# A change to a kernel

A Trainium2 kernel in raw Bass. Each change is traced through the code before it is run; then its result is given, and at the end why.

## The inputs

From the reference program:

~~~python
D_MODEL = 1024
BATCH = 1
SEQ = 512
DEPTH = 1
DEC_BATCH = 8
DEC_SEQ = 8
PAST_LEN = 4096
PAGE_SIZE = 128
MIX_WIDTH = D_MODEL
POOL_CH = MIX_WIDTH // 2
CONV_CH = MIX_WIDTH - POOL_CH
POOL_WINDOWS = (2, 4, 8, 16)
N_POOL_GROUPS = len(POOL_WINDOWS)
POOL_GROUP = POOL_CH // N_POOL_GROUPS
POOL_BUF = max(POOL_WINDOWS) - 1
CONV_TAPS = 31
CONV_BUF = CONV_TAPS - 1
IN_COLS = POOL_CH + 2 * CONV_CH
N_EXPERTS = 32
TOP_K = 4
D_FF = D_MODEL
SWIGLU_LIMIT = 7.0
SWIGLU_ALPHA = 1.702
MOE_BLOCK = 128
RMS_EPS = 1e-5
LN_EPS = 1e-5
kernel_name = "hymba_pool_conformer_moe_step"
_drawn_inputs = setup_inputs
def setup_inputs(seed: int = 0) -> dict:
    key = jax.random.key(seed)
    ks = jax.random.split(key, 24)
    f = jnp.float32
    nrm = lambda k, shape, s: jax.random.normal(k, shape, f) * s
    return {
        "x_prompt": nrm(ks[0], (BATCH, SEQ, D_MODEL), 1.0),
        "x_sample": nrm(ks[1], (DEC_BATCH, DEC_SEQ, D_MODEL), 1.0),
        "state_pool": nrm(ks[2], (DEPTH, DEC_BATCH, POOL_BUF, POOL_CH), 1.0),
        "state_conv": nrm(ks[3], (DEPTH, DEC_BATCH, CONV_BUF, CONV_CH), 0.5),
        "g_mix": 1.0 + nrm(ks[4], (DEPTH, D_MODEL), 0.1),
        "w_in": nrm(ks[5], (DEPTH, D_MODEL, IN_COLS), D_MODEL ** -0.5),
        "pool_w": nrm(ks[6], (DEPTH, N_POOL_GROUPS, POOL_GROUP, POOL_GROUP), POOL_GROUP ** -0.5),
        "pool_scale": 1.0 + nrm(ks[7], (DEPTH, POOL_CH), 0.1),
        "conv_w": nrm(ks[8], (DEPTH, CONV_TAPS, CONV_CH), CONV_TAPS ** -0.5),
        "conv_b": nrm(ks[9], (DEPTH, CONV_CH), 0.01),
        "conv_ln_g": 1.0 + nrm(ks[10], (DEPTH, CONV_CH), 0.1),
        "conv_ln_b": nrm(ks[11], (DEPTH, CONV_CH), 0.01),
        "w_out": nrm(ks[12], (DEPTH, MIX_WIDTH, D_MODEL), MIX_WIDTH ** -0.5),
        "g_moe": 1.0 + nrm(ks[13], (DEPTH, D_MODEL), 0.1),
        "w_router": nrm(ks[14], (DEPTH, D_MODEL, N_EXPERTS), D_MODEL ** -0.5),
        "b_router": nrm(ks[15], (DEPTH, N_EXPERTS), 0.01),
        "w_gate_up": nrm(ks[16], (DEPTH, N_EXPERTS, D_MODEL, 2 * D_FF), D_MODEL ** -0.5),
        "b_gate_up": nrm(ks[17], (DEPTH, N_EXPERTS, 2 * D_FF), 0.01),
        "w_down": nrm(ks[18], (DEPTH, N_EXPERTS, D_FF, D_MODEL), D_FF ** -0.5),
        "b_down": nrm(ks[19], (DEPTH, N_EXPERTS, D_MODEL), 0.01),
        "g_final": 1.0 + nrm(ks[20], (D_MODEL,), 0.1),
    }
def setup_inputs(seed=0):
    import zlib
    import numpy as np
    out = dict(_drawn_inputs(seed))
    spreads = {}
    factors = {'conv_ln_b': 2.997, 'b_gate_up': 8.0, 'b_down': 8.0, 'b_router': 2.718}
    for name, (base, spread) in spreads.items():
        noise = np.random.default_rng([zlib.crc32(name.encode()), seed]).standard_normal(out[name].shape)
        drawn = base * np.exp(spread * noise) if base else spread * noise
        out[name] = __import__('jax').numpy.asarray(drawn.astype(out[name].dtype))
    for name, factor in factors.items():
        out[name] = (out[name] * factor).astype(out[name].dtype)
    return out
~~~

## The kernel

This version passes the check below. Parts that the changes do not touch are left out, as marked.

~~~python
from contextlib import ExitStack
import concourse.bass as bass
# ... lines 3 to 8 stand in the diff
ALU = mybir.AluOpType
ACT = mybir.ActivationFunctionType
AX = mybir.AxisListType
WINDOWS = (2, 4, 8, 16)
TOP_K = 4
RMS_EPS = 1e-5
LN_EPS = 1e-5
# ... lines 16 to 22 stand in the diff
                    w_gate_up, b_gate_up, w_down, b_down, g_final,
                    y_prompt, y_sample, pool_prompt, conv_prompt, pool_sample, conv_sample,
                    normed_dram, rows_dram):
    _, SEQ, D = x_prompt.shape
    NB, NT, _ = x_sample.shape
    NS = NB * NT
    T = SEQ + NS
    CH = pool_scale.shape[1]
    G = CH // P
    TAPS = conv_w.shape[1]
    PB, CB = state_pool.shape[2], state_conv.shape[2]
    E = w_router.shape[2]
    K = D // P
    FF = w_down.shape[2]
    KF = FF // P
    rows = [P] * (SEQ // P) + [NS]
    J = len(rows)
# ... lines 40 to 49 stand in the diff
            return ctx.enter_context(nc.sbuf_tensor(name, shape, dt))
        def sem(name):
            return ctx.enter_context(nc.semaphore(name))
# ... lines 53 to 90 stand in the diff
        cwT = sb("cwT", [P, G, TAPS])
        ident = sb("ident", [P, P])
        before = sb("before", [P, P], F16)
        ones = sb("ones", [P, P], F16)
# ... lines 95 to 101 stand in the diff
        mv = sb("mv", [P, J, 2])
        st = sb("st", [P, 6])
        lnr = sb("lnr", [P, 2, J])
        fix = sb("fix", [P, PB])
# ... lines 106 to 115 left out
        desti = sb("desti", [P, 3, J, TOP_K], I32)
        dmod = sb("dmod", [P, 2, J, TOP_K])
        nth = sb("nth", [P, TOP_K])
        none = sb("none", [P, COLS])
# ... lines 120 to 145 stand in the diff
        s_proj, s_sig, s_glu, s_u, s_convp, s_convs, s_z, s_pm, s_pool = (
            sem(n) for n in ("s_proj", "s_sig", "s_glu", "s_u", "s_convp", "s_convs", "s_z", "s_pm", "s_pool"))
        s_tail, s_tailev, s_cache, s_lnf, s_var, s_std, s_nrm, s_lnb, s_conv = (
            sem(n) for n in ("s_tail", "s_tailev", "s_cache", "s_lnf", "s_var", "s_std", "s_nrm", "s_lnb", "s_conv"))
# ... lines 150 to 158 stand in the diff
        s_comb, s_ss3, s_rs3, s_fin, s_out = (sem(n) for n in ("s_comb", "s_ss3", "s_rs3", "s_fin", "s_out"))
        s_L = sem("s_L")
        s_hrst = [sem(f"s_hrst{i}") for i in range(2)]
        s_tout = [sem(f"s_tout{i}") for i in range(2)]
        s_newest = sem("s_newest")
        s_row = sem("s_row")
# ... lines 165 to 181 stand in the diff
        def n_loops(eng):
            eng.wait_ge(s_tab, 2)
            return eng.value_load(nit_i[0:1, 1:2], min_val=E // 2 - 1, max_val=(E + MAX_OVER) // 2 - 1)
        def chunk_view(s, a):
            return ring[:, s, :].rearrange("p (a n) -> p a n", a=a)
        @block.sync
        def _(sp):
            for j in range(J):
                src = x_prompt[0, j * P:(j + 1) * P, :] if j < J - 1 else x_sample.rearrange("b t d -> (b t) d")
# ... lines 191 to 218 stand in the diff
            nit = n_loops(sp)
            with sp.Fori(0, nit) as it:
                e = [sp.value_load(blk_i[0:1, bass.ds(2 * it + n, 1)], min_val=0, max_val=E - 1) for n in (1, 2, 3)]
                for u in range(2):
# ... lines 223 to 229 stand in the diff
            for j in range(J):
                if j >= RING // 2:
                    sp.wait_ge(s_comb, TOP_K * (j - RING // 2 + 1))
                sp.dma_start(choices(j), rows_dram[j * P * TOP_K:(j * P + rows[j]) * TOP_K, :].rearrange("(p k) n -> p (k n)", k=TOP_K)
                             ).then_inc(s_gat[j], 16)
        @block.gpsimd
        def _(g):
# ... lines 237 to 256 left out
            def gather(n0, it):
                n = n0 + 2 * it
                b = n0 % 2
                g.wait_ge(s_idx, n + 1)
                if n0 >= 2:
                    g.wait_ge(s_txd, n - 1)
                g.sem_inc(s_issued, 1)
                g.indirect_dma_start(row_buf[b][:, :], None, normed_dram[:, :],
                                     bass.IndirectOffsetOnAxis(ap=idx_cur[b][:, 0:1], axis=0),
                                     bounds_check=T - 1, oob_is_err=False).then_inc(s_xg[b], 16)
            def scatter(i0, it):
                i, b = i0 + 2 * it, i0 % 2
                g.wait_ge(s_row, i + 1)
                g.wait_ge(s_y, i + 1)
                g.sem_inc(s_issued, 1)
                g.indirect_dma_start(rows_dram[:, :], bass.IndirectOffsetOnAxis(ap=row_cur[b][:, 0:1], axis=0),
                                     y_sb[b][:, :], None, bounds_check=TOP_K * T - 1, oob_is_err=False).then_inc(s_yst[b], 16)
            for n, (src, own, ready) in enumerate(((u_s, PB, s_u), (glu_s, CB, s_glu))):
                g.wait_ge(ready, 2 * G)
# ... lines 276 to 289 stand in the diff
            for n, (v, a) in enumerate(((g_mix, 8), (g_moe, 8), (pool_scale, 4), (conv_b, 4), (conv_ln_g, 4), (conv_ln_b, 4))):
                r = (0, 8, 16, 20, 24, 28)[n]
                act.dma_start(vec_rows[r:r + a, :], v[0].rearrange("(k p) -> k p", p=P)).then_inc(s_vec, 16)
            act.dma_start(cw_rows, conv_w[0]).then_inc(s_vec, 16)
            act.dma_start(sp_rows, state_pool[0].rearrange("b r c -> (b r) c")).then_inc(s_vec, 16)
            for a in range(2):
                act.dma_start(sc_rows[:, a, :], state_conv[0, a * NB // 2:(a + 1) * NB // 2].rearrange("b r c -> (b r) c")).then_inc(s_vec, 16)
# ... lines 297 to 304 stand in the diff
                return act.activation(out=s, in_=src, func=ACT.Square, accum_out=out)
# ... lines 306 to 312 stand in the diff
            act.wait_ge(s_rs, 1)
            for j in range(J):
                if j >= 2:
                    act.wait_ge(s_tx, 2 * (j - 1))
                act.activation(out=row_buf[j % 2][0:rows[j], :], in_=h[0:rows[j], j, :], func=ACT.Copy,
                               scale=ss[0:rows[j], 2, j:j + 1]).then_inc(s_xr, 1)
# ... lines 319 to 354 left out
            for j in range(J):
                act.wait_ge(s_lnb, j + 1)
                for c in range(G):
                    act.activation(out=yT[:, G + c, j * P:j * P + rows[j]], in_=ps[:, 4 + j % 2, c * P:c * P + rows[j]],
                                   func=ACT.Silu, scale=lng[:, c:c + 1], bias=lnb[:, c:c + 1]).then_inc(s_conv, 1)
# ... lines 360 to 414 stand in the diff
                               bias=eps[0:r, :]).then_inc(s_ss3, 1)
                act.wait_ge(s_fin, j + 1)
                dst = y_prompt[0, j * P:(j + 1) * P, :] if j < J - 1 else y_sample.rearrange("b t d -> (b t) d")
# ... lines 418 to 420 left out
        def _(dve):
            chain = [0]
            def link(ins):
                chain[0] += 1
                ins.then_inc(s_chain, 1)
                dve.wait_ge(s_chain, chain[0])
# ... lines 427 to 438 left out
            def scaled(out, half, gT, r):
                return dve.tensor_tensor(out, ps[:, half, :].rearrange("p (k t) -> p k t", k=HALF)[:, :, 0:r],
                                         gT[:, HALF * half:HALF * half + HALF].unsqueeze(2).to_broadcast([P, HALF, r]), ALU.mult)
# ... lines 442 to 495 left out
            for j in range(J):
                r, bank = rows[j], (0, 1, 2, 3, 6)[j]
                if j >= 2:
# ... lines 499 to 509 stand in the diff
                dve.tensor_tensor(L[0:r, j, :], ps[0:r, 4, j * E:(j + 1) * E], br[0:r, :], ALU.add).then_inc(s_L, 1)
# ... lines 511 to 514 left out
            for j in range(J):
# ... lines 516 to 528 stand in the diff
            for j in range(J):
                last = dve.tensor_tensor(oh[:, j], iota_s[:, 0:E].unsqueeze(1).to_broadcast([P, TOP_K, E]),
                                         idxf[:, j, :].unsqueeze(2).to_broadcast([P, TOP_K, E]), ALU.is_equal)
# ... lines 532 to 570 left out
            for j in range(J):
# ... lines 572 to 578 left out
                dve.tensor_scalar(inB[:, :, 0, :], inB[:, :, 0, :], tokid[:, j:j + 1], None, ALU.mult).then_inc(s_ab, 1)
            dve.tensor_copy(blk_e[:, 0:E], iota_s[:, 0:E])
            link(dve.tensor_tensor(cmp[:], iota_s[:, 0:COLS - E].unsqueeze(2).to_broadcast([P, COLS - E, E]),
# ... lines 582 to 588 stand in the diff
            dve.tensor_scalar(nit_i[:, 1:2], nit_i[:, 0:1], 1, None, ALU.arith_shift_right).then_inc(s_tab, 1)
            dve.wait_ge(s_inv, J)
            choice = ps[:, 4, J * E + COLS:J * E + 2 * COLS]
# ... lines 592 to 596 left out
            def tokens(i0, it):
                b = i0 % 2
                if i0 >= 2:
                    dve.wait_ge(s_xg[b], 16 * (i0 // 2) + 16 * it)
                dve.tensor_copy(idx_cur[b][:], slot_tok[:, bass.ds(i0 + 2 * it, 1)]).then_inc(s_idx, 1)
            def places(i0, it):
                b = i0 % 2
                if i0 >= 2:
                    dve.wait_ge(s_yst[b], 16 * (i0 // 2) + 16 * it)
# ... lines 606 to 654 stand in the diff
                for k in range(TOP_K):
                    n = j * TOP_K + k
# ... lines 657 to 667 left out
        def _(pe):
# ... lines 669 to 680 left out
            def turn(src, r, first, ready, done):
                for half in range(2):
                    if first is not None:
                        pe.wait_ge(ready, first + half)
                    for m in range(HALF):
                        k = HALF * half + m
                        last = pe.transpose(ps[:, half, m * P:m * P + r], src[0:r, k * P:(k + 1) * P], ident[0:r, 0:r])
                    last.then_inc(done, 1)
            for j in range(J):
                pe.wait_ge(s_xr, j + 1)
# ... lines 691 to 711 stand in the diff
                    last = pe.transpose(ps[0:r, bank, c * P:(c + 1) * P], src(c), ident[:])
                last.then_inc(s_tail, 1)
            tails_of(lambda c: u_p[:, c, PB + SEQ - PB:], PB, 0)
# ... lines 715 to 739 left out
            for j in range(J):
                r = rows[j]
                pe.wait_ge(s_nrm, j + 1)
                if j >= 2:
                    pe.wait_ge(s_conv, G * (j - 1))
# ... lines 745 to 752 stand in the diff
                if j >= 2:
# ... lines 754 to 760 stand in the diff
                r = rows[j]
                pe.wait_ge(s_hr, j + 1)
                turn(row_buf[j % 2], r, 2 * j - 1 if j else None, s_hnT, s_rt)
# ... lines 764 to 766 left out
                for k in range(K):
# ... lines 768 to 777 stand in the diff
            output(1)
            pe.wait_ge(s_conv, G * J)
            for j in range(J):
# ... lines 781 to 790 stand in the diff
                    pe.matmul(ps[:, 5, j * E:(j + 1) * E], lhsT=ones[:], rhs=mask[:, i, :], start=i == 0, stop=False)
                r = rows[j]
                pe.matmul(ps[:, 5, j * E:(j + 1) * E], lhsT=before[0:r, :], rhs=mask[0:r, j, :], start=j == 0, stop=True)
            for j in range(J):
                r = rows[j]
                last = pe.matmul(ps[:, 5, J * E:(J + 1) * E], lhsT=ones[0:r, :], rhs=mask[0:r, j, :], start=j == 0, stop=j == J - 1)
            last.then_inc(s_rank, 1)
            for j in range(J):
                r = rows[j]
                pe.wait_ge(s_ab, j + 1)
                for k in range(TOP_K):
                    last = pe.matmul(ps[:, 4, J * E:J * E + 2 * COLS], lhsT=inA[0:r, k, :], rhs=inB[0:r, k, :, :],
# ... lines 803 to 865 stand in the diff
            turn_x(2, 0)
            down(0, 0)
            turn_h(1, 0)
            nit = n_loops(pe)
            with pe.Fori(0, nit) as it:
                for u in range(2):
                    gate_up(2 + u, it)
# ... lines 873 to 879 stand in the diff
_OUTS = [(1, 512, 1024), (8, 8, 1024), (1, 1, 15, 512), (1, 1, 30, 512), (1, 8, 15, 512), (1, 8, 30, 512)]
# ... lines 881 to 891 left out
    for i, shape in enumerate(_OUTS):
# ... lines 893 to 898 left out
~~~

## The check

Each version is built for the chip and then run in the instruction-level simulator with its race detector on. The run must end, and the outputs must be finite and agree with the reference within bounds. A version can fail by a data race, a semaphore race, a deadlock, NaN or inf, wrong values, a read of memory that it has not written, or a refusal by the build. The simulator fills memory that was never written with NaN and refuses most reads of bytes that still belong to an earlier tile. The race detector takes semaphore waits and drains, with what follows from them, as order. Queue order serves between TensorE's matmuls and transposes, except in the row-tile case below; on another engine it does not order a compute instruction's write after an earlier compute instruction's read, whatever the distance. It also counts as data races, when nothing orders them, two engines on one PSUM bank and 32-partition quadrant, reads included; two matmuls from different row tiles of one tiling mode into one bank and quadrant; and two Pool instructions in which different Q7 cores both read or both write the same 16 partitions, the cores being counted from each operand's start partition. A wait on an engine's compute instruction covers its earlier compute instructions. Most reads of SBUF or PSUM bytes last written under another tensor's name are refused, padding included.

## Change 1, to the kernel above

~~~diff
--- before.py
+++ after.py
@@ -3,6 +3,7 @@
 from concourse import mybir
 P = 128
 F32 = mybir.dt.float32
+F32R = mybir.dt.float32r
 F16 = mybir.dt.float16
 I32 = mybir.dt.int32
 U32 = mybir.dt.uint32
@@ -16,7 +17,7 @@
 NO_ROW = 1 << 16
 LIMIT = 7.0
 ALPHA = 1.702
-RING = 8
+RING = 4
 SLOT = 2048
 def hybrid_moe_step(nc, x_prompt, x_sample, state_pool, state_conv, g_mix, w_in, pool_w, pool_scale,
                     conv_w, conv_b, conv_ln_g, conv_ln_b, w_out, g_moe, w_router, b_router,
@@ -40,10 +41,9 @@
     MAX_OVER = TOP_K * T // P
     COLS = E + MAX_OVER + 2
     GU_CHUNKS, DN_CHUNKS = K, KF // 2
-    IN_CHUNKS, OUT_CHUNKS = 6, K // 2
-    MIX_CHUNKS = IN_CHUNKS + OUT_CHUNKS
+    IN_CHUNKS = 6
     assert D == 1024 and CH == 512 and FF == D and SEQ == 512 and NS == 64
-    assert (2 * (GU_CHUNKS + DN_CHUNKS)) % RING == 0
+    assert GU_CHUNKS % RING == 0 and DN_CHUNKS == RING
     HALF = 4
     with ExitStack() as ctx:
         def sb(name, shape, dt=F32):
@@ -53,38 +53,6 @@
         ring = sb("ring", [P, RING, SLOT])
         h = sb("h", [P, J, D])
         row_buf = [sb(f"row_buf{i}", [P, D]) for i in range(2)]
-        xT = [sb(f"xT{i}", [P, K, P]) for i in range(2)]
-        mixT = sb("mixT", [P, K, T])
-        xnT = mixT
-        yT = mixT
-        u_p = sb("u_p", [P, G, PB + SEQ])
-        u_s = sb("u_s", [P, G, NB, PB + NT])
-        glu_p = sb("glu_p", [P, G, CB + SEQ])
-        glu_s = sb("glu_s", [P, G, NB, CB + NT])
-        shared = sb("shared", [P, 2, G * T])
-        conv = shared[:, 0, :].rearrange("p (c t) -> p c t", c=G)
-        z = shared[:, 1, :].rearrange("p (c t) -> p c t", c=G)
-        flat = shared[:, :, :].rearrange("p a n -> p (a n)")
-        gate_s, up_s, sig_s = (flat[:, n * FF:(n + 1) * FF] for n in range(3))
-        sig_p = [sb(f"sig_p{i}", [P, T]) for i in range(2)]
-        win_p = [sb(f"win_p{i}", [P, PB + SEQ]) for i in range(2)]
-        win_s = [sb(f"win_s{i}", [P, NB, PB + NT]) for i in range(2)]
-        newest = [xT[i][:, 0:2, :].rearrange("p k t -> p (k t)").rearrange("p (c t) -> p c t", c=G) for i in range(2)]
-        spare = mixT[:, :, :].rearrange("p k t -> p (k t)")
-        hT = spare[:, 0:FF].rearrange("p (k t) -> p k t", k=KF)
-        gfin = spare[:, FF:FF + D]
-        oh = spare[:, 2048:2048 + J * TOP_K * E].rearrange("p (j k e) -> p j k e", j=J, k=TOP_K)
-        inA = spare[:, 3840:3840 + TOP_K * P // 2].bitcast(F16).rearrange("p (k s) -> p k s", k=TOP_K)
-        inB = spare[:, 4096:4096 + TOP_K * COLS].bitcast(F16).rearrange("p (k a n) -> p k a n", k=TOP_K, a=2)
-        cmp = spare[:, 3072:3072 + (COLS - E) * E].rearrange("p (n e) -> p n e", e=E)
-        y_sb = [sb(f"y_sb{i}", [P, D]) for i in range(2)]
-        bias = sb("bias", [E, 2 * FF + D])
-        vec_rows = sb("vec_rows", [32, P])
-        cw_rows = y_sb[0][0:TAPS, CH:2 * CH]
-        sp_rows = y_sb[0][0:NB * PB, 0:CH]
-        sc_rows = y_sb[1][0:NB // 2 * CB, :].rearrange("p (a n) -> p a n", a=2)
-        tails = [y_sb[0][:, 512:1024], sb("tail1", [64, CH])]
-        poolw = sb("poolw", [P, G, P])
         router = sb("router", [P, K, E])
         br = sb("br", [P, E])
         vecT = sb("vecT", [P, 32])
@@ -95,7 +63,8 @@
         iota_s = sb("iota_s", [P, P])
         tokid = sb("tokid", [P, J])
         base1 = sb("base1", [P, E])
-        part = sb("part", [P, 1])
+        part = sb("part", [2 * E, 1])
+        low = sb("low", [2 * E, 1])
         inv = sb("inv", [P, PB])
         eps = sb("eps", [P, 1])
         ss = sb("ss", [P, 4, J])
@@ -120,26 +89,74 @@
         tok_f = sb("tok_f", [P, COLS])
         blk_e = sb("blk_e", [P, COLS])
         blk_i = sb("blk_i", [1, COLS], I32)
-        selm = sb("selm", [E, COLS])
+        selm = sb("selm", [2 * E, COLS])
         slot_tok = sb("slot_tok", [P, COLS], U32)
         slot_row = sb("slot_row", [P, COLS], U32)
         idx_cur = [sb(f"idx_cur{i}", [P, 1], U32) for i in range(2)]
         row_cur = [sb(f"row_cur{i}", [P, 1], U32) for i in range(2)]
-        sel_cur = [sb(f"sel_cur{i}", [E, P]) for i in range(2)]
+        sel_cur = [sb(f"sel_cur{i}", [2 * E, P], F32R) for i in range(2)]
         nit_f = sb("nit_f", [P, 2])
         nit_i = sb("nit_i", [P, 2], I32)
         ps = ctx.enter_context(nc.psum_tensor("ps", [P, 8, 512], F32))
         psg = ps[:, 4:6, :].rearrange("p b n -> p (b n)")
         psu = ps[:, 6:8, :].rearrange("p b n -> p (b n)")
         psd = ps[:, 2:4, :].rearrange("p b n -> p (b n)")
-        gmixT, gmoeT = vecT[:, 0:8], vecT[:, 8:16]
+        pst = ps[:, 0:2, :].rearrange("p b n -> p (b n)")
+        with ExitStack() as mix:
+            def mb(name, shape, dt=F32):
+                return mix.enter_context(nc.sbuf_tensor(name, shape, dt))
+            wout = mb("wout", [P, K, D])
+            shared = mb("shared", [P, 2, G * T])
+            u_p = mb("u_p", [P, G, PB + SEQ])
+            u_s = mb("u_s", [P, G, NB, PB + NT])
+            glu_p = mb("glu_p", [P, G, CB + SEQ])
+            glu_s = mb("glu_s", [P, G, NB, CB + NT])
+            win_p = [mb(f"win_p{i}", [P, PB + SEQ]) for i in range(2)]
+            win_s = [mb(f"win_s{i}", [P, NB, PB + NT]) for i in range(2)]
+            sig_p = [mb(f"sig_p{i}", [P, T]) for i in range(2)]
+            stage = [mb(f"stage{i}", [P, D]) for i in range(2)]
+            xT = [mb(f"xT{i}", [P, K, P]) for i in range(2)]
+            vec_rows = mb("vec_rows", [32, P])
+            poolw = mb("poolw", [P, G, P])
+            gmoe = mb("gmoe", [P, D])
+            mixT = mb("mixT", [P, K, T])
+        xnT = mixT
+        yT = mixT
+        conv = shared[:, 0, :].rearrange("p (c t) -> p c t", c=G)
+        z = shared[:, 1, :].rearrange("p (c t) -> p c t", c=G)
+        junk = shared[:, 0, 0:D]
+        cw_rows = stage[0][0:TAPS, CH:2 * CH]
+        sp_rows = stage[0][0:NB * PB, 0:CH]
+        sc_rows = stage[1][0:NB // 2 * CB, :].rearrange("p (a n) -> p a n", a=2)
+        tails = [stage[0][:, 512:1024], stage[1][:, 0:512]]
+        newest = [xT[i][:, 0:2, :].rearrange("p k t -> p (k t)").rearrange("p (c t) -> p c t", c=G) for i in range(2)]
+        spare = mixT[:, :, :].rearrange("p k t -> p (k t)")
+        oh = spare[:, 2048:2048 + J * TOP_K * E].rearrange("p (j k e) -> p j k e", j=J, k=TOP_K)
+        cmp = spare[:, 3072:3072 + (COLS - E) * E].rearrange("p (n e) -> p n e", e=E)
+        inA = spare[:, 3840:3840 + TOP_K * P // 2].bitcast(F16).rearrange("p (k s) -> p k s", k=TOP_K)
+        inB = spare[:, 4096:4096 + TOP_K * COLS].bitcast(F16).rearrange("p (k a n) -> p k a n", k=TOP_K, a=2)
+        w_hi = sb("w_hi", [P, RING, SLOT], F32R)
+        w_lo = sb("w_lo", [P, RING, SLOT], F32R)
+        swi = sb("swi", [P, 3 * FF])
+        bias = sb("bias", [2 * E, 2 * FF + D], F32R)
+        x_hi, x_lo = sb("x_hi", [P, K, P], F32R), sb("x_lo", [P, K, P], F32R)
+        h_hi, h_lo = sb("h_hi", [P, KF, P], F32R), sb("h_lo", [P, KF, P], F32R)
+        y_sb = [sb(f"y_sb{i}", [P, D]) for i in range(2)]
+        gfin = sb("gfin", [P, D])
+        gate_s, up_s, sig_s = (swi[:, n * FF:(n + 1) * FF] for n in range(3))
+        bias_raw = swi[0:2 * E, :]
+        gmixT = vecT[:, 0:8]
         pscale, convb, lng, lnb = (vecT[:, 16 + 4 * n:20 + 4 * n] for n in range(4))
         s_cst = sem("s_cst")
         s_pad = sem("s_pad")
         s_vec = sem("s_vec")
         s_x = [sem(f"s_x{j}") for j in range(J)]
         s_ring = [sem(f"s_ring{n}") for n in range(RING)]
+        s_win = sem("s_win")
+        s_hi, s_lo = sem("s_hi"), sem("s_lo")
         s_used = sem("s_used")
+        s_wout, s_gmoe, s_biasp, s_dsel = sem("s_wout"), sem("s_gmoe"), sem("s_biasp"), sem("s_dsel")
+        s_x_hi, s_x_lo, s_h_hi, s_h_lo = (sem(n) for n in ("s_x_hi", "s_x_lo", "s_h_hi", "s_h_lo"))
         s_poolw, s_router, s_bias, s_gfin = sem("s_poolw"), sem("s_router"), sem("s_bias"), sem("s_gfin")
         s_tsmall, s_small = sem("s_tsmall"), sem("s_small")
         s_ss, s_rs, s_xr, s_tx, s_xnT = (sem(n) for n in ("s_ss", "s_rs", "s_xr", "s_tx", "s_xnT"))
@@ -150,9 +167,9 @@
         s_op, s_h, s_ss2, s_rs2, s_hr, s_rt, s_hnT, s_log, s_mask = (
             sem(n) for n in ("s_op", "s_h", "s_ss2", "s_rs2", "s_hr", "s_rt", "s_hnT", "s_log", "s_mask"))
         s_vs, s_exp, s_rank, s_ab, s_inv, s_tab = (sem(n) for n in ("s_vs", "s_exp", "s_rank", "s_ab", "s_inv", "s_tab"))
-        s_idx, s_sel, s_txd, s_xT, s_gu, s_gs, s_free, s_act, s_hdn = (
-            sem(n) for n in ("s_idx", "s_sel", "s_txd", "s_xT", "s_gu", "s_gs", "s_free", "s_act", "s_hdn"))
-        s_up, s_thd, s_hT, s_down, s_y, s_bump = (sem(n) for n in ("s_up", "s_thd", "s_hT", "s_down", "s_y", "s_bump"))
+        s_idx, s_sel, s_txd, s_gu, s_gs, s_free, s_act, s_hdn = (
+            sem(n) for n in ("s_idx", "s_sel", "s_txd", "s_gu", "s_gs", "s_free", "s_act", "s_hdn"))
+        s_thd, s_down, s_y = (sem(n) for n in ("s_thd", "s_down", "s_y"))
         s_xg = [sem(f"s_xg{i}") for i in range(2)]
         s_yst = [sem(f"s_yst{i}") for i in range(2)]
         s_gat = [sem(f"s_gat{i}") for i in range(J)]
@@ -165,17 +182,14 @@
         s_issued = sem("s_issued")
         s_chain = sem("s_chain")
         block = ctx.enter_context(nc.Block(no_gpsimd_drain=True))
-        RING_BASE = [48, 48, 32, 32, 32, 32, 16, 16]
-        def slot_of(c0):
-            return (c0 + MIX_CHUNKS) % RING
-        def landed(c0, it):
-            s = slot_of(c0)
-            uses = (c0 + MIX_CHUNKS) // RING - (2 if s < 2 else 1) + 1
-            return RING_BASE[s] + 16 * uses + it * (16 * 2 * (GU_CHUNKS + DN_CHUNKS) // RING)
+        RING_BASE = [64, 64, 32, 32]
+        PER_LOOP = 2 * (GU_CHUNKS + DN_CHUNKS)
         def gu_chunk(i0):
             return 0 if i0 == 0 else 12 * i0 - 4
-        def dn_chunk(i0):
-            return 12 * i0 + 16
+        def dn_chunk(i0, last=False):
+            return 12 * i0 + (8 if last else 16)
+        def landed(c0, it):
+            return RING_BASE[c0 % RING] + 16 * (c0 // RING + 1) + 16 * PER_LOOP // RING * it
         def choices(j):
             s = 2 * j % RING
             return ring[0:rows[j], s:s + 2, :].rearrange("p s n -> p (s n)")
@@ -191,28 +205,29 @@
                 sp.dma_start(h[0:rows[j], j, :], src).then_inc(s_x[j], 16)
             win = w_in[0].rearrange("(k p) n -> p k n", p=P)
             for q in range(IN_CHUNKS):
+                if q >= RING:
+                    sp.wait_ge(s_win, q - RING + 1)
                 for a in range(2):
                     col = CH + (a * G + q) * P if q < G else ((q - G) * 2 + a) * P
-                    dst = ring[:, q, a * K * P:(a + 1) * K * P].rearrange("p (k n) -> p k n", k=K)
-                    sp.dma_start(dst, win[:, :, col:col + P]).then_inc(s_ring[q], 16)
-            for m in range(OUT_CHUNKS):
-                n = IN_CHUNKS + m
-                if n >= RING:
-                    sp.wait_ge(s_used, n - RING + 1)
-                sp.dma_start(chunk_view(n % RING, 2),
-                             w_out[0].rearrange("(k p) n -> p k n", p=P)[:, 2 * m:2 * m + 2, :]).then_inc(s_ring[n % RING], 16)
+                    dst = ring[:, q % RING, a * K * P:(a + 1) * K * P].rearrange("p (k n) -> p k n", k=K)
+                    sp.dma_start(dst, win[:, :, col:col + P]).then_inc(s_ring[q % RING], 16)
+                if q == RING - 1:
+                    sp.dma_start(wout[:], w_out[0].rearrange("(k p) n -> p k n", p=P)).then_inc(s_wout, 16)
             def load(c0, it, src, a):
-                sp.wait_ge(s_used, c0 + MIX_CHUNKS - RING + 1 + 24 * it)
-                dst = chunk_view(slot_of(c0), a) if a > 1 else ring[:, slot_of(c0), :]
-                sp.dma_start(dst, src).then_inc(s_ring[slot_of(c0)], 16)
+                if c0 >= RING:
+                    sp.wait_ge(s_lo, c0 - RING + 1 + PER_LOOP * it)
+                else:
+                    sp.wait_ge(s_win, (5, 6, 3, 4)[c0])
+                dst = chunk_view(c0 % RING, a) if a > 1 else ring[:, c0 % RING, :]
+                sp.dma_start(dst, src).then_inc(s_ring[c0 % RING], 16)
             def load_gu(i0, it, e):
                 w = w_gate_up[0, bass.ds(e, 1), :, :].rearrange("a (k p) n -> p (a k) n", p=P)
                 for k in range(GU_CHUNKS):
                     load(gu_chunk(i0) + k, it, w[:, k, :], 1)
-            def load_dn(i0, it, e, c0=None):
+            def load_dn(i0, it, e, last=False):
                 w = w_down[0, bass.ds(e, 1), :, :].rearrange("a (k p) n -> p (a k) n", p=P)
                 for m in range(DN_CHUNKS):
-                    load((dn_chunk(i0) if c0 is None else c0) + m, it, w[:, 2 * m:2 * m + 2, :], 2)
+                    load(dn_chunk(i0, last) + m, it, w[:, 2 * m:2 * m + 2, :], 2)
             load_gu(0, 0, 0)
             load_gu(1, 0, 1)
             load_dn(0, 0, 0)
@@ -223,7 +238,7 @@
                     load_gu(2 + u, it, e[u + 1])
                     load_dn(1 + u, it, e[u])
             e = sp.value_load(blk_i[0:1, bass.ds(2 * nit + 1, 1)], min_val=0, max_val=E - 1)
-            load_dn(1, nit, e, c0=gu_chunk(2))
+            load_dn(1, nit, e, last=True)
             sp.wait_ge(s_down, 2 + 2 * nit)
             sp.wait_ge(s_yst[0], 16 * (nit + 1))
             sp.wait_ge(s_yst[1], 16 * (nit + 1))
@@ -276,14 +291,14 @@
                 g.tensor_copy(newest[n].rearrange("p c (b t) -> p c b t", b=NB), src[:, :, :, own:]).then_inc(s_newest, 1)
             g.wait_ge(s_hrst[0], 16 * 3)
             g.wait_ge(s_hrst[1], 16 * 2)
-            for n0 in range(3):
+            for n0 in range(4):
                 gather(n0, 0)
-            scatter(0, 0)
             nit = n_loops(g)
             with g.Fori(0, nit) as it:
                 for u in range(2):
-                    gather(3 + u, it)
-                    scatter(1 + u, it)
+                    scatter(u, it)
+                    gather(4 + u, it)
+            scatter(0, nit)
             scatter(1, nit)
         @block.scalar
         def _(act):
@@ -297,8 +312,7 @@
             act.dma_start(poolw[:], pool_w[0].rearrange("g p n -> p g n")).then_inc(s_poolw, 16)
             act.dma_start(router[:], w_router[0].rearrange("(k p) n -> p k n", p=P)).then_inc(s_router, 16)
             act.dma_start(br[:], b_router.to_broadcast([P, E])).then_inc(s_router, 16)
-            act.dma_start(bias[:, 0:2 * FF], b_gate_up[0]).then_inc(s_bias, 16)
-            act.dma_start(bias[:, 2 * FF:], b_down[0]).then_inc(s_bias, 16)
+            act.dma_start(gmoe[:], g_moe.to_broadcast([P, D])).then_inc(s_gmoe, 16)
             act.dma_start(pool_sample[0, :, 0:PB - NT, :], state_pool[0, :, NT:, :]).then_inc(s_cache, 16)
             act.dma_start(conv_sample[0, :, 0:CB - NT, :], state_conv[0, :, NT:, :]).then_inc(s_cache, 16)
             def squares(src, out, r, s):
@@ -306,7 +320,7 @@
             act.wait_ge(s_pad, 8)
             for j in range(J):
                 act.wait_ge(s_x[j], 16)
-                act.activation(out=flat[0:rows[j], 0:D], in_=h[0:rows[j], j, :], func=ACT.Square,
+                act.activation(out=junk[0:rows[j], :], in_=h[0:rows[j], j, :], func=ACT.Square,
                                accum_out=ss[0:rows[j], 0, j:j + 1]).then_inc(s_ss, 1)
                 act.wait_ge(s_ss, j + 1)
             act.activation(out=ss[:, 1, :], in_=ss[:, 0, :], func=ACT.Sqrt, scale=1.0 / D, bias=eps[:]).then_inc(s_ss, 1)
@@ -360,55 +374,76 @@
             for j in range(J):
                 r = rows[j]
                 act.wait_ge(s_h, j + 1)
-                act.activation(out=flat[0:r, 0:D], in_=h[0:r, j, :], func=ACT.Square,
+                act.activation(out=junk[0:r, :], in_=h[0:r, j, :], func=ACT.Square,
                                accum_out=ss[0:r, 0, j:j + 1]).then_inc(s_ss2, 1)
                 act.wait_ge(s_ss2, 2 * j + 1)
                 act.activation(out=ss[0:r, 1, j:j + 1], in_=ss[0:r, 0, j:j + 1], func=ACT.Sqrt, scale=1.0 / D,
                                bias=eps[0:r, :]).then_inc(s_ss2, 1)
-                act.wait_ge(s_rs2, j + 1)
-                if j >= 2:
-                    act.wait_ge(s_rt, 2 * (j - 1))
-                    act.wait_ge(s_hrst[j % 2], 16 * (j // 2))
-                act.activation(out=row_buf[j % 2][0:r, :], in_=h[0:r, j, :], func=ACT.Copy,
-                               scale=ss[0:r, 3, j:j + 1]).then_inc(s_hr, 1)
                 act.wait_ge(s_hr, j + 1)
                 act.dma_start(normed_dram[j * P:j * P + r, :], row_buf[j % 2][0:r, :]).then_inc(s_hrst[j % 2], 16)
-            act.dma_start(gfin, g_final.rearrange("(a n) -> a n", a=1).to_broadcast([P, D])).then_inc(s_gfin, 16)
+                for half in range(2):
+                    act.wait_ge(s_rt, 2 * j + half + 1)
+                    act.activation(out=xT[j % 2][:, HALF * half:HALF * half + HALF, 0:r],
+                                   in_=ps[:, half, :].rearrange("p (k t) -> p k t", k=HALF)[:, :, 0:r],
+                                   func=ACT.Copy).then_inc(s_hnT, 1)
+            for a in range(2):
+                act.dma_start(bias_raw[a * E:(a + 1) * E, 0:2 * FF], b_gate_up[0]).then_inc(s_bias, 16)
+                act.dma_start(bias_raw[a * E:(a + 1) * E, 2 * FF:], b_down[0]).then_inc(s_bias, 16)
             act.wait_ge(s_vs, 1)
             act.activation(out=gates[:], in_=dmod[:, 0], func=ACT.Exp).then_inc(s_exp, 1)
-            def sigmoid(i0, it):
+            def high(c0, it):
+                act.wait_ge(s_ring[c0 % RING], landed(c0, it))
+                if c0 >= RING:
+                    act.wait_ge(s_used, c0 - RING + 1 + PER_LOOP * it)
+                act.activation(out=w_hi[:, c0 % RING, :], in_=ring[:, c0 % RING, :], func=ACT.Copy).then_inc(s_hi, 1)
+            def x_high(i0, it):
+                act.wait_ge(s_txd, i0 + 1 + 2 * it)
+                act.activation(out=x_hi[:].rearrange("p k t -> p (k t)"), in_=pst, func=ACT.Copy).then_inc(s_x_hi, 1)
+            def h_high(i0, it):
+                act.wait_ge(s_thd, i0 + 1 + 2 * it)
+                act.activation(out=h_hi[:].rearrange("p k t -> p (k t)"), in_=pst, func=ACT.Copy, scale=1.0 / ALPHA).then_inc(s_h_hi, 1)
+            def silu(i0, it):
                 act.wait_ge(s_gs, i0 + 1 + 2 * it)
-                act.activation(out=sig_s, in_=gate_s, func=ACT.Sigmoid, scale=ALPHA).then_inc(s_act, 1)
-            def hidden(i0, it):
-                act.wait_ge(s_thd, i0 + 1 + 2 * it)
-                act.activation(out=spare[:, 0:FF], in_=ps[:, 0:2, :].rearrange("p b n -> p (b n)"),
-                               func=ACT.Copy).then_inc(s_hT, 1)
+                act.activation(out=sig_s, in_=gate_s, func=ACT.Silu, scale=ALPHA).then_inc(s_act, 1)
             def result(i0, it):
                 act.wait_ge(s_row, i0 + 1 + 2 * it)
                 act.wait_ge(s_down, i0 + 1 + 2 * it)
                 act.activation(out=y_sb[i0 % 2][:], in_=psd, func=ACT.Copy).then_inc(s_y, 1)
+            def step(i0, it):
+                for k in range(GU_CHUNKS):
+                    high(gu_chunk(i0) + k, it)
+                    if k == RING - 1:
+                        if i0 >= 2:
+                            result(i0 - 2, it)
+                        if i0 >= 1:
+                            h_high(i0 - 1, it)
+                if i0 >= 1:
+                    for m in range(DN_CHUNKS):
+                        high(dn_chunk(i0 - 1) + m, it)
+                x_high(i0 + 1, it)
+                silu(i0, it)
             act.wait_ge(s_cache, 32)
             for n in range(2):
                 act.wait_ge(s_tout[n], 32)
-            act.wait_ge(s_bump, 1)
-            sigmoid(0, 0)
-            hidden(0, 0)
-            sigmoid(1, 0)
-            result(0, 0)
-            hidden(1, 0)
+            act.wait_ge(s_bias, 64)
+            act.activation(out=bias[:], in_=bias_raw, func=ACT.Copy).then_inc(s_biasp, 1)
+            x_high(0, 0)
+            step(0, 0)
+            step(1, 0)
             nit = n_loops(act)
             with act.Fori(0, nit) as it:
-                sigmoid(2, it)
-                result(1, it)
-                hidden(2, it)
-                sigmoid(3, it)
-                result(2, it)
-                hidden(3, it)
+                step(2, it)
+                step(3, it)
+            result(0, nit)
+            h_high(1, nit)
+            for m in range(DN_CHUNKS):
+                high(dn_chunk(1, last=True) + m, nit)
             result(1, nit)
+            act.dma_start(gfin[:], g_final.rearrange("(a n) -> a n", a=1).to_broadcast([P, D])).then_inc(s_gfin, 16)
             for j in range(J):
                 r = rows[j]
                 act.wait_ge(s_comb, TOP_K * (j + 1))
-                act.activation(out=flat[0:r, 0:D], in_=h[0:r, j, :], func=ACT.Square,
+                act.activation(out=gate_s[0:r, :], in_=h[0:r, j, :], func=ACT.Square,
                                accum_out=ss[0:r, 0, j:j + 1]).then_inc(s_ss3, 1)
                 act.wait_ge(s_ss3, 2 * j + 1)
                 act.activation(out=ss[0:r, 1, j:j + 1], in_=ss[0:r, 0, j:j + 1], func=ACT.Sqrt, scale=1.0 / D,
@@ -499,11 +534,7 @@
                     dve.wait_ge(s_lnb, j - 1)
                 dve.tensor_scalar(sig_p[j % 2][0:r, 0:CH], ps[0:r, bank, :], mv[0:r, j, 0:1], lnr[0:r, 1, j:j + 1],
                                   ALU.subtract, ALU.mult).then_inc(s_nrm, 1)
-            def scores(j):
-                r = rows[j]
-                for half in range(2):
-                    dve.wait_ge(s_rt, 2 * j + half + 1)
-                    scaled(xT[j % 2][:, HALF * half:HALF * half + HALF, 0:r], half, gmoeT, r).then_inc(s_hnT, 1)
+            dve.wait_ge(s_gmoe, 16)
             def topk(j):
                 r = rows[j]
                 dve.wait_ge(s_log, j + 1)
@@ -516,13 +547,15 @@
                 r, b = rows[j], 6 - 4 * (j % 2)
                 dve.wait_ge(s_op, j + 1)
                 dve.tensor_tensor(h[0:r, j, :], h[0:r, j, :], ps[0:r, b:b + 2, :].rearrange("p b n -> p (b n)"), ALU.add).then_inc(s_h, 1)
-                if j >= 1:
-                    scores(j - 1)
                 dve.wait_ge(s_ss2, 2 * j + 2)
-                dve.reciprocal(ss[0:r, 3, j:j + 1], ss[0:r, 1, j:j + 1]).then_inc(s_rs2, 1)
+                link(dve.reciprocal(ss[0:r, 3, j:j + 1], ss[0:r, 1, j:j + 1]))
+                if j >= 2:
+                    dve.wait_ge(s_rt, 2 * (j - 1))
+                    dve.wait_ge(s_hrst[j % 2], 16 * (j // 2))
+                dve.scalar_tensor_tensor(out=row_buf[j % 2][0:r, :], in0=h[0:r, j, :], scalar=ss[0:r, 3, j:j + 1],
+                                         in1=gmoe[0:r, :], op0=ALU.mult, op1=ALU.mult).then_inc(s_hr, 1)
                 if j >= 1:
                     topk(j - 1)
-            scores(J - 1)
             topk(J - 1)
             dve.tensor_tensor(dmod[:, 0], v8[:, :, 0:TOP_K], v8[:, :, 0:1].to_broadcast([P, J, TOP_K]), ALU.subtract).then_inc(s_vs, 1)
             link(dve.tensor_copy(idxf[:], i8[:, :, 0:TOP_K]))
@@ -582,7 +615,9 @@
                                    total.unsqueeze(1).to_broadcast([P, COLS - E, E]), ALU.is_ge))
             link(dve.tensor_reduce(blk_e[:, E:], cmp[:], AX.X, ALU.add))
             link(dve.tensor_scalar(blk_e[:, E:], blk_e[:, E:], float(E - 1), None, ALU.min))
-            link(dve.tensor_scalar(selm[:], blk_e[0:E, :], part[0:E, :], None, ALU.is_equal))
+            link(dve.tensor_scalar(low[:], part[:], float(E), float(-E), ALU.is_ge, ALU.mult))
+            link(dve.tensor_tensor(low[:], low[:], part[:], ALU.add))
+            link(dve.tensor_scalar(selm[:], blk_e[0:2 * E, :], low[:], None, ALU.is_equal))
             dve.tensor_copy(blk_i[:], blk_e[0:1, :]).then_inc(s_tab, 1)
             link(dve.tensor_scalar(nit_f[:, 0:1], total[:, E - 1:E], float(E - 1), None, ALU.add))
             link(dve.tensor_copy(nit_i[:, 0:1], nit_f[:, 0:1]))
@@ -606,49 +641,58 @@
                 dve.tensor_copy(row_cur[b][:], slot_row[:, bass.ds(i0 + 2 * it, 1)]).then_inc(s_row, 1)
             def select(i0, it):
                 if i0 >= 2:
-                    dve.wait_ge(s_down, i0 - 1 + 2 * it)
-                dve.tensor_copy(sel_cur[i0 % 2][:], selm[:, bass.ds(i0 + 2 * it, 1)].to_broadcast([E, P])).then_inc(s_sel, 1)
-            def spread(i0, it):
-                i = i0 + 2 * it
-                dve.wait_ge(s_txd, i + 1)
-                for half in range(2):
-                    scaled(xT[i0 % 2][:, HALF * half:HALF * half + HALF, :], half, gmoeT, P).then_inc(s_xT, 1)
+                    dve.wait_ge(s_dsel, i0 - 1 + 2 * it)
+                dve.tensor_copy(sel_cur[i0 % 2][:], selm[:, bass.ds(i0 + 2 * it, 1)].to_broadcast([2 * E, P])).then_inc(s_sel, 1)
+            def low_part(c0, it):
+                dve.wait_ge(s_hi, c0 + 1 + PER_LOOP * it)
+                dve.tensor_tensor(w_lo[:, c0 % RING, :], ring[:, c0 % RING, :], w_hi[:, c0 % RING, :].bitcast(F32),
+                                  ALU.subtract).then_inc(s_lo, 1)
+            def x_low(i0, it):
+                dve.wait_ge(s_x_hi, i0 + 1 + 2 * it)
+                dve.tensor_tensor(x_lo[:].rearrange("p k t -> p (k t)"), pst, x_hi[:].bitcast(F32).rearrange("p k t -> p (k t)"),
+                                  ALU.subtract).then_inc(s_x_lo, 1)
+            def h_low(i0, it):
+                dve.wait_ge(s_h_hi, i0 + 1 + 2 * it)
+                dve.scalar_tensor_tensor(out=h_lo[:].rearrange("p k t -> p (k t)"), in0=pst, scalar=1.0 / ALPHA,
+                                         in1=h_hi[:].bitcast(F32).rearrange("p k t -> p (k t)"),
+                                         op0=ALU.mult, op1=ALU.subtract).then_inc(s_h_lo, 1)
             def swiglu(i0, it):
                 i = i0 + 2 * it
                 dve.wait_ge(s_gu, i + 1)
                 dve.tensor_scalar(gate_s, psg, LIMIT, None, ALU.min).then_inc(s_gs, 1)
                 dve.tensor_scalar(up_s, psu, LIMIT, -LIMIT, ALU.min, ALU.max).then_inc(s_free, 1)
                 dve.wait_ge(s_free, i + 1)
-                dve.wait_ge(s_gs, i + 1)
-                dve.scalar_tensor_tensor(out=up_s, in0=up_s, scalar=1.0, in1=gate_s, op0=ALU.add, op1=ALU.mult).then_inc(s_up, 1)
-                dve.wait_ge(s_up, i + 1)
                 dve.wait_ge(s_act, i + 1)
-                dve.tensor_tensor(up_s, up_s, sig_s, ALU.mult).then_inc(s_hdn, 1)
-                dve.wait_ge(s_hdn, i + 1)
+                dve.scalar_tensor_tensor(out=up_s, in0=up_s, scalar=1.0, in1=sig_s, op0=ALU.add, op1=ALU.mult).then_inc(s_hdn, 1)
+            def step(i0, it):
+                tokens(i0 + 2, it)
+                for k in range(GU_CHUNKS):
+                    low_part(gu_chunk(i0) + k, it)
+                    if k == RING - 1 and i0 >= 1:
+                        h_low(i0 - 1, it)
+                if i0 >= 1:
+                    for m in range(DN_CHUNKS):
+                        low_part(dn_chunk(i0 - 1) + m, it)
+                    places(i0 - 1, it)
+                swiglu(i0, it)
+                x_low(i0 + 1, it)
+                select(i0 + 1, it)
             tokens(0, 0)
             tokens(1, 0)
-            places(0, 0)
-            places(1, 0)
             select(0, 0)
-            dve.wait_ge(s_hnT, 2 * J)
-            dve.engine_nop().then_inc(s_bump, 1)
-            spread(0, 0)
-            select(1, 0)
-            for i0 in range(2):
-                tokens(i0 + 2, 0)
-                spread(i0 + 1, 0)
-                swiglu(i0, 0)
-                if i0:
-                    select(2, 0)
-                    places(2, 0)
+            dve.wait_ge(s_biasp, 1)
+            dve.tensor_tensor(bias[E:2 * E, :], bias_raw[E:2 * E, :], bias[E:2 * E, :].bitcast(F32), ALU.subtract).then_inc(s_biasp, 1)
+            x_low(0, 0)
+            step(0, 0)
+            step(1, 0)
             nit = n_loops(dve)
             with dve.Fori(0, nit) as it:
-                for u in range(2):
-                    tokens(4 + u, it)
-                    spread(3 + u, it)
-                    swiglu(2 + u, it)
-                    select(3 + u, it)
-                    places(3 + u, it)
+                step(2, it)
+                step(3, it)
+            h_low(1, nit)
+            places(1, nit)
+            for m in range(DN_CHUNKS):
+                low_part(dn_chunk(1, last=True) + m, nit)
             dve.wait_ge(s_gfin, 16)
             for j in range(J):
                 r = rows[j]
@@ -691,21 +735,20 @@
                 turn(row_buf[j % 2], rows[j], 2 * j - 1 if j else None, s_xnT, s_tx)
             pe.wait_ge(s_xnT, 2 * J)
             for q in range(IN_CHUNKS):
-                pe.wait_ge(s_ring[q], 32)
+                pe.wait_ge(s_ring[q % RING], 32 * (q // RING + 1))
                 b = 2 + 2 * (q % 2)
                 if q in (2, 3, 4, 5):
                     pe.wait_ge(s_glu, 2 * (q - 1))
                 for a in range(2):
-                    w = ring[:, q, a * K * P:(a + 1) * K * P].rearrange("p (k n) -> p k n", k=K)
+                    w = ring[:, q % RING, a * K * P:(a + 1) * K * P].rearrange("p (k n) -> p k n", k=K)
                     for k in range(K):
                         pe.matmul(ps[:, b + a, :], lhsT=w[:, k, :], rhs=xnT[:, k, 0:SEQ], start=k == 0, stop=k == K - 1)
                     for k in range(K):
                         last = pe.matmul(ps[:, 6 + q % 2, a * NS:(a + 1) * NS], lhsT=w[:, k, :], rhs=xnT[:, k, SEQ:T],
                                          start=k == 0, stop=k == K - 1)
                 last.then_inc(s_proj, 1)
-                pe.nop().then_inc(s_used, 1) if False else None
                 pe.wait_ge(s_proj, q + 1)
-                pe.sem_inc(s_used, 1)
+                pe.sem_inc(s_win, 1)
             pe.wait_ge(s_u, 2 * G)
             def tails_of(src, r, bank):
                 for c in range(G):
@@ -745,8 +788,6 @@
                 for c in range(G):
                     last = pe.transpose(ps[:, 4 + j % 2, c * P:c * P + r], sig_p[j % 2][0:r, c * P:(c + 1) * P], ident[0:r, 0:r])
                 last.then_inc(s_lnb, 1)
-            def wout(k):
-                return chunk_view((IN_CHUNKS + k // 2) % RING, 2)[:, k % 2, :]
             def output(j):
                 r, b = rows[j], 6 - 4 * (j % 2)
                 pe.wait_ge(s_conv, G * (j + 1))
@@ -754,7 +795,7 @@
                     pe.wait_ge(s_h, j - 1)
                 for k in range(K):
                     for n in range(2):
-                        last = pe.matmul(ps[0:r, b + n, :], lhsT=yT[:, k, j * P:j * P + r], rhs=wout(k)[:, n * 512:(n + 1) * 512],
+                        last = pe.matmul(ps[0:r, b + n, :], lhsT=yT[:, k, j * P:j * P + r], rhs=wout[:, k, n * 512:(n + 1) * 512],
                                          start=k == 0, stop=k == K - 1)
                 last.then_inc(s_op, 1)
             def logits(j):
@@ -768,10 +809,7 @@
                     last = pe.matmul(ps[0:r, 4, j * E:(j + 1) * E], lhsT=xT[j % 2][:, k, 0:r], rhs=router[:, k, :],
                                      start=k == 0, stop=k == K - 1)
                 last.then_inc(s_log, 1)
-            pe.wait_ge(s_ring[6], 16)
-            pe.wait_ge(s_ring[7], 16)
-            pe.wait_ge(s_ring[0], 48)
-            pe.wait_ge(s_ring[1], 48)
+            pe.wait_ge(s_wout, 16)
             pe.wait_ge(s_router, 32)
             pe.wait_ge(s_nrm, J)
             output(0)
@@ -781,10 +819,6 @@
                 logits(j)
                 if j + 2 < J:
                     output(j + 2)
-                if j + 2 == J - 1:
-                    pe.wait_ge(s_op, J)
-                    for _ in range(OUT_CHUNKS):
-                        pe.sem_inc(s_used, 1)
             pe.wait_ge(s_mask, 1)
             for j in range(J):
                 for i in range(j):
@@ -803,63 +837,63 @@
                                      start=j == 0 and k == 0, stop=j == J - 1 and k == TOP_K - 1)
                 last.then_inc(s_inv, 1)
             def turn_x(i0, it):
-                b, i = i0 % 2, i0 + 2 * it
+                i, b = i0 + 2 * it, i0 % 2
                 pe.wait_ge(s_xg[b], 16 * (i0 // 2 + 1) + 16 * it)
                 if i0 >= 2:
-                    pe.wait_ge(s_hT, i - 1)
+                    pe.wait_ge(s_h_lo, i - 1)
                 for k in range(K):
                     last = pe.transpose(ps[:, k // HALF, k % HALF * P:(k % HALF + 1) * P], row_buf[b][:, k * P:(k + 1) * P], ident[:])
                 last.then_inc(s_txd, 1)
             def turn_h(i0, it):
                 i = i0 + 2 * it
                 pe.wait_ge(s_hdn, i + 1)
-                pe.wait_ge(s_xT, 2 * i + 4)
+                pe.wait_ge(s_x_lo, i + 2)
                 for k in range(KF):
                     last = pe.transpose(ps[:, k // HALF, k % HALF * P:(k % HALF + 1) * P], up_s[:, k * P:(k + 1) * P], ident[:])
                 last.then_inc(s_thd, 1)
+            def product(banks, hi, lo, whi, wlo, stop):
+                for lhs, w in ((hi, whi), (hi, wlo), (lo, whi)):
+                    for n in range(banks.shape[1]):
+                        last = pe.matmul(banks[:, n, :], lhsT=lhs, rhs=w[:, n * 512:(n + 1) * 512], start=False,
+                                         stop=stop and lhs is lo)
+                return last
             def gate_up(i0, it):
                 i, b = i0 + 2 * it, i0 % 2
-                pe.wait_ge(s_xT, 2 * i + 2)
+                pe.wait_ge(s_x_lo, i + 1)
                 pe.wait_ge(s_sel, i + 1)
                 if i0:
                     pe.wait_ge(s_free, i)
-                    pe.wait_ge(s_gs, i)
                 for n in range(4):
                     pe.matmul(ps[:, 4 + n, :], lhsT=sel_cur[b][:], rhs=bias[:, n * 512:(n + 1) * 512], start=True, stop=False)
                 for k in range(K):
                     c = gu_chunk(i0) + k
-                    pe.wait_ge(s_ring[slot_of(c)], landed(c, it))
-                    for n in range(4):
-                        last = pe.matmul(ps[:, 4 + n, :], lhsT=xT[b][:, k, :], rhs=ring[:, slot_of(c), n * 512:(n + 1) * 512],
-                                         start=False, stop=k == K - 1)
+                    pe.wait_ge(s_lo, c + 1 + PER_LOOP * it)
+                    last = product(ps[:, 4:8, :], x_hi[:, k, :], x_lo[:, k, :], w_hi[:, c % RING, :], w_lo[:, c % RING, :], k == K - 1)
                     last.then_inc(s_used if k < K - 1 else s_gu, 1)
                 pe.wait_ge(s_gu, i + 1)
                 pe.sem_inc(s_used, 1)
-            def down(i0, it, c0=None):
+            def down(i0, it, last_block=False):
                 i, b = i0 + 2 * it, i0 % 2
-                pe.wait_ge(s_hT, i + 1)
+                pe.wait_ge(s_h_lo, i + 1)
                 if i0:
                     pe.wait_ge(s_y, i)
                 for n in range(2):
-                    pe.matmul(ps[:, 2 + n, :], lhsT=sel_cur[b][:], rhs=bias[:, 2 * FF + n * 512:2 * FF + (n + 1) * 512],
-                              start=True, stop=False)
+                    last = pe.matmul(ps[:, 2 + n, :], lhsT=sel_cur[b][:], rhs=bias[:, 2 * FF + n * 512:2 * FF + (n + 1) * 512],
+                                     start=True, stop=False)
+                last.then_inc(s_dsel, 1)
                 for k in range(KF):
-                    c = (dn_chunk(i0) if c0 is None else c0) + k // 2
+                    c = dn_chunk(i0, last_block) + k // 2
                     if k % 2 == 0:
-                        pe.wait_ge(s_ring[slot_of(c)], landed(c, it))
-                    for n in range(2):
-                        last = pe.matmul(ps[:, 2 + n, :], lhsT=hT[:, k, :],
-                                         rhs=chunk_view(slot_of(c), 2)[:, k % 2, n * 512:(n + 1) * 512],
-                                         start=False, stop=k == KF - 1)
+                        pe.wait_ge(s_lo, c + 1 + PER_LOOP * it)
+                    part_of = slice(k % 2 * D, (k % 2 + 1) * D)
+                    last = product(ps[:, 2:4, :], h_hi[:, k, :], h_lo[:, k, :], w_hi[:, c % RING, part_of], w_lo[:, c % RING, part_of], k == KF - 1)
                     if k % 2:
                         last.then_inc(s_used if k < KF - 1 else s_down, 1)
                 pe.wait_ge(s_down, i + 1)
                 pe.sem_inc(s_used, 1)
-            pe.wait_ge(s_bias, 32)
-            pe.wait_ge(s_bump, 1)
+            pe.wait_ge(s_biasp, 2)
             turn_x(0, 0)
             gate_up(0, 0)
-            pe.wait_ge(s_xT, 2)
             turn_x(1, 0)
             turn_h(0, 0)
             gate_up(1, 0)
@@ -873,7 +907,7 @@
                     turn_x(3 + u, it)
                     down(1 + u, it)
                     turn_h(2 + u, it)
-            down(1, nit, c0=gu_chunk(2))
+            down(1, nit, last_block=True)
 _INS = ["x_prompt", "x_sample", "state_pool", "state_conv", "g_mix", "w_in", "pool_w", "pool_scale", "conv_w", "conv_b",
         "conv_ln_g", "conv_ln_b", "w_out", "g_moe", "w_router", "b_router", "w_gate_up", "b_gate_up", "w_down", "b_down",
         "g_final"]
~~~

### Trace

**Step 1. Hunks in order.**
- RING falls from 8 to 4, F32R is added, and w_out leaves the ring.
- `mix` scope: early buffers (wout, shared, u/glu, win, sig_p, stage, xT, gmoe, mixT) are freed, and w_hi, w_lo, swi, bias, x_hi/lo, h_hi/lo, y_sb and gfin take those bytes.
- part, selm, sel_cur and bias now have 64 rows.
- New semaphores are s_win, s_hi, s_lo, s_wout, s_gmoe, s_x_*, s_h_*, s_dsel, s_biasp. s_xT, s_hT, s_up and s_bump go.
- Chunk tables: RING_BASE, PER_LOOP, `dn_chunk(last)`.
- Sync: new load waits. Pool: four gathers first, the first scatter moved into the loop.
- ACT: bias copy, `high`, `x_high`, `h_high`, `silu`, `step`. DVE: gmoe product, `low_part`, `step`, final tail.
- PE: three-product matmuls, new waits.

**Step 2. Do the overlaid buffers collide?** Offsets inside the reused span, in bytes:
- Early, about: wout 0–32768, shared to 51200, u_p to 59632, u_s to 62576, glu_p to 71248, glu_s to 76112, win_p to 80328, win_s to 81800, sig_p to 86408, stage to 94600, xT to 102792, vec_rows and poolw to 105352, gmoe to 109448, mixT to 127880.
- Late: w_hi 0–32768, w_lo to 65536, swi to 77824, bias to 90112, x and h parts to 106496, y_sb to 114688, gfin to 118784.

w_hi sits on wout. ACT reaches `high` only after `act.wait_ge(s_h, j + 1)` for every j, and s_h follows s_op, PE's last wout read. bias touches stage 0, and `act.wait_ge(s_tout[n], 32)` precedes its copy. gfin covers about spare elements 1310–2334 and so meets oh at 2048, but it is loaded after the last `result`. inA (3840), inB (4096) and cmp (3072) lie above that. The main total falls from the earlier version's, since the ring gives back 32 KiB, so space is not the issue. Some early readers stand in lines left out.

**Step 3. Ring counts.** w_in uses slots 0,1 twice and 2,3 once, two DMAs each: 64, 64, 32, 32, equal to RING_BASE. First weight loads wait s_win 5, 6, 3, 4, which are the last w_in users of slots 0 to 3. Chunks: gu0 0–7, gu1 8–15, dn0 16–19, gu2 20–27, dn1 28–31, gu3 32–39, dn2 40–43; the next trip adds 24, and 24 is a multiple of 4. The last down uses 20 + 24·nit. `load` waits s_lo ≥ c−3, so chunk c−4 has been read by DVE and, through s_hi, by ACT. `high` waits s_used ≥ c−3; PE gives one increment per chunk in that order. These counts agree.

**Step 4. Does the pipeline deadlock?** Block 0: turn_x(0), x_high, x_low, gate_up(0); chunks 4–7 wait on s_used 1–4, supplied by chunks 0–3. ACT then waits s_txd 2, and turn_x(1) needs only gather(1). silu(0) and swiglu(0) follow, then turn_h(0). Block 1: h_high(0) sits after chunk 11, which needs s_used 8, given by the end of gate_up(0). Chunks 16–19 need s_used 13–16, all from gate_up(1). select(2) waits s_dsel 1 from down(0), which needs s_h_lo 1 and s_lo 20, both already available. In the first trip, high(23) needs s_used 20, the end of down(0); result(0) needs s_row 1 and s_down 1. No cycle appears.

**Step 5. Operand and value checks.** Each h_low and x_low has one PSUM input. Matmul operands are F32R on both sides, written as F32R by ACT or DVE. silu(αg) carries a factor α, and `scale=1.0 / ALPHA` removes it. `low` maps 32–63 to 0–31, so selm picks the high and the low bias row. bias_raw's four DMAs give 64. The later swiglu write over swi is ordered through s_biasp 2, PE and s_gu.

**Step 6. idx_cur and sel_cur reuse.** In every `step`, `tokens(i0 + 2, it)` has an argument of at least 2, so its s_xg wait is always emitted. For it=1, tokens(4,1) waits s_xg[0] ≥ 48, the third gather on that buffer. `select(i0 + 1, it)` inside the loop has arguments 3 and 4, so its s_dsel wait is emitted too.

**Step 7. row_cur reuse: is the same true of `places`?** Its guard is:
`if i0 >= 2: dve.wait_ge(s_yst[b], 16 * (i0 // 2) + 16 * it)`
The new step calls `places(i0 - 1, it)`. In the Fori body, `step(2, it)` calls places(1, it) and `step(3, it)` calls places(2, it). For places(1, it) the guard is false when the Python is traced, so no wait is emitted on any trip. The old loop called places(3 + u, it), always guarded.

Trip it=0: places(1,0) is the first write of row_cur[1], and it needs no wait. places(2,0) waits s_yst[0] ≥ 16.
Trip it=1: places(1,1) writes row_cur[1] for block 3. Its previous reader is scatter(1,0), whose indirect DMA takes `row_cur[b][:, 0:1]` with b=1. n_loops gives at least 15 trips, so this happens.

**Step 8. Does another wait order them?** Before places(1,1), DVE has waited on: tokens(4,1), s_xg[0] ≥ 48, which is gather(4,0), issued on Pool before scatter(1,0); s_hi up to the dn1 chunks, which leads to s_used of gate_up(2,1); and s_h_hi. PE's turn_x(3,1), which waits for gather(5,0), comes after gate_up(2,1), so it is not implied. The Trainium skill's DMA page says only the full semaphore count means that a DMA's data has landed, and that placing two DMAs on one queue is not a substitute for waiting on it. s_yst[1] is waited on only by sync at the very end.

**Step 9. y_sb[1] too.** `result(1, it)` in step(3, it) waits s_row and s_down only. In the old order s_row implied the scatter's completion; now s_row 2·it+2 comes from the unguarded places(1, it). Thus s_row no longer orders ACT's write of y_sb[1] at it=1 after scatter(1,0)'s read of y_sb[1]. The final places(1, nit) and result(1, nit) have the same gap. Buffer 0 is safe through places(2, it).

**Step 10. Remaining places.** The combine uses slots 2j % 4 with `s_comb` ≥ 4·(j−1), after s_down 2+2·nit; consistent. Final scatters give s_yst nit+1 on each buffer, as sync waits. The last gather, n=2·nit+3, uses column 51 at most out of 52.

**Step 11. Weighing.** The counts and overlays hold. The missing s_yst[1] wait leaves DVE's write of row_cur[1] unordered with a scatter's read from the second trip on, whatever the schedule. Values could well come out right by timing, but the detector goes by order. The forecast is a data race.

Verdict before the run: it fails with a data race (chance of passing: 4 in 100).

### Result

The version failed with a data race.

~~~text
RaceCondition: Single-core race (core 0)
WRITE(row_cur1) without proper synchronization with prior op READ(row_cur1) that updates s_yst1 to 16, but this WRITE only waited on s_yst1 >= 0.
Prior Instruction I-530 :  PL DMACopy out=[dt.float32@choice_rows_dram_set:[[1024, 2304], [1, 1024]]] in=[dt.float32@y_sb1_set:[[1024, 128], [1, 1024]], dt.uint32@row_cur1_set:[[1, 128], [1, 1]], R[Pool_val_2303_528]] queue=qPoolDynamic mode=Copy oob_is_err=False cce_op=AluOpType.bypass single_packet=False ant_dge_precooked=False  update:S[s_yst1]+=16
Current Instruction I-3154 : DVE TensorCopy out=[dt.uint32@row_cur1_set:[[1, 128], [1, 1]]] in=[dt.uint32@slot_row_set:R[DVE_tmp_3159][[52, 128], [1, 1]]]  update:S[s_row]++1
~~~

## Trying a fix

Steps 7 to 9 found this. I-3154 is `places(1, it)` writing `row_cur1`; I-530 is `scatter(1, 0)`, whose completion brings `s_yst1` to 16. The guard `if i0 >= 2:` drops the wait, hence `s_yst1 >= 0`. Widening it also covers `y_sb1` and the final call.

~~~diff
--- before.py
+++ after.py
@@ -637,5 +637,5 @@
             def places(i0, it):
                 b = i0 % 2
-                if i0 >= 2:
+                if i0 >= 1:
                     dve.wait_ge(s_yst[b], 16 * (i0 // 2) + 16 * it)
                 dve.tensor_copy(row_cur[b][:], slot_row[:, bass.ds(i0 + 2 * it, 1)]).then_inc(s_row, 1)
~~~

For `places(1, it)` the count becomes 16·it: zero on the first trip, then exactly the earlier scatters of buffer 1; the last call waits 16·nit. `result` inherits the order through `s_row`. No cycle appears: `scatter(1, it)` needs `s_row` and `s_y` from the same trip, before DVE reaches the new wait in the next. The remaining risk is a fault in the combine tail or in values, which the stopped run never reached. Chance of passing: 87 in 100.

The patched version passed the check.

The patched version passed, so the race on `row_cur1` is gone and no second fault showed in the tail; it was not run on a chip. The patch cures the fault: 16·it counts exactly the earlier scatters of buffer 1, so no order is added beyond the need. It keeps the place of every call and all of the change. The printed code shows no other call whose needed wait is dropped in the loop.

## Why change 1 failed

The deciding rule is that an engine's write over a buffer that a DMA reads must be ordered after that read. Here the wait for the scatter's full completion count, which by the Trainium skill's DMA page shows that its data has landed, gave that order; a guard settled while the Python is traced removes that wait for every trip alike. Before the change the loop's arguments were 3 and 4, so the guard always let the wait through. A chip has no other ordering either, so the hazard is real there, though much work separates the two and no run on a chip has shown a wrong value.

The trace in hindsight. The forecast was right. Step 7 decided it, and Step 8 closed the other orders; its counts hold: `tokens(4,1)` waits 32 + 16 = 48, the third gather on buffer 0. One reason in Step 2 is false, though its conclusion stands: `wout` takes the 32 KiB that the ring gives back, and the total falls because late buffers reuse the early ones' bytes.

Step 9's second fault, `y_sb[1]`, is real by the code in the final `result(1, nit)`, but the first run stopped before showing it. The patched version lacks it: `result(1, it)` waits `s_row` ≥ 2 + 2·it, an increment of `places(1, it)`, which now waits `s_yst[1]` ≥ 16·it. The tail's `places(1, nit)` and `result(1, nit)` are ordered in the same way. Step 2 admitted early readers in left-out lines; the patched version leaves that overlay as it was, and it passed.

To carry over. When a helper omits its wait for small trace-time arguments and a change shifts its calls inside or after a runtime loop, list the arguments passed there and check that each call that needs the wait still emits it; then check what else, like `y_sb` here, relied on that wait through its semaphore.
